# A change to a kernel

A Trainium2 kernel in Tile. Each change is traced through the code before it is run; then its result is given, and at the end why.

## The inputs

From the reference program:

~~~python
D_MODEL = 2048
BATCH = 1
SEQ = 256
DEPTH = 1
D_MIX = D_MODEL
D_SSD = D_MIX // 2
SSD_HEAD_DIM = 64
SSD_HEADS = D_SSD // SSD_HEAD_DIM
SSD_GROUPS = 2
SSD_HEADS_PER_GROUP = SSD_HEADS // SSD_GROUPS
SSD_STATE = 128
SSD_CONV = 5
SSD_CHUNK = 128
SSD_CONV_DIM = D_SSD + 2 * SSD_GROUPS * SSD_STATE
D_POOL = D_MIX - D_SSD
POOL_WINDOWS = (2, 4, 8, 16)
POOL_GROUPS = len(POOL_WINDOWS)
POOL_GROUP_DIM = D_POOL // POOL_GROUPS
D_IN_PROJ = D_SSD + SSD_CONV_DIM + 2 * SSD_HEADS + D_POOL
D_FF = 5632
FFN_CONV = 3
D_PLE = 256
EPS = 1e-6
kernel_name = "hybrid_ssd_pool_convglu_encoder_block"
F32 = jnp.float32
_drawn_inputs = setup_inputs
def setup_inputs(seed: int = 0) -> dict:
    key = jax.random.key(seed)
    ks = jax.random.split(key, 24)
    nrm = lambda k, shape, s: jax.random.normal(k, shape, F32) * s
    gain = lambda k: 1.0 + 0.02 * jax.random.normal(k, (DEPTH, D_MODEL), F32)
    dt0 = jnp.exp(jax.random.uniform(ks[6], (DEPTH, 2, SSD_HEADS), F32,
                                     np.log(1e-3).astype(np.float32), np.log(1e-1).astype(np.float32)))
    dt_bias = dt0 + jnp.log(-jnp.expm1(-dt0))
    return {
        "x": jax.random.normal(ks[0], (BATCH, SEQ, D_MODEL), F32),
        "p": jax.random.normal(ks[1], (DEPTH, BATCH, SEQ, D_PLE), F32),
        "mix_norm_pre": gain(ks[2]),
        "mix_norm_post": gain(ks[3]),
        "w_in": nrm(ks[4], (DEPTH, D_MODEL, D_IN_PROJ), D_MODEL ** -0.5),
        "ssd_conv_w": nrm(ks[5], (DEPTH, SSD_CONV, SSD_CONV_DIM), SSD_CONV ** -0.5),
        "ssd_conv_b": nrm(ks[7], (DEPTH, SSD_CONV_DIM), 0.02),
        "ssd_dt_bias": dt_bias,
        "ssd_a_log": jnp.log(jax.random.uniform(ks[8], (DEPTH, 2, SSD_HEADS), F32, 1.0, 16.0)),
        "ssd_d": 1.0 + 0.1 * jax.random.normal(ks[9], (DEPTH, SSD_HEADS), F32),
        "ssd_norm": 1.0 + 0.02 * jax.random.normal(ks[10], (DEPTH, D_SSD), F32),
        "pool_w": nrm(ks[11], (DEPTH, POOL_GROUPS, POOL_GROUP_DIM, POOL_GROUP_DIM), POOL_GROUP_DIM ** -0.5),
        "pool_scale": 1.0 + 0.1 * jax.random.normal(ks[12], (DEPTH, D_POOL), F32),
        "w_out": nrm(ks[13], (DEPTH, D_MIX, D_MODEL), D_MIX ** -0.5),
        "ffn_norm_pre": gain(ks[14]),
        "ffn_norm_post": gain(ks[15]),
        "w_ffn_up": nrm(ks[16], (DEPTH, D_MODEL, 2 * D_FF), D_MODEL ** -0.5),
        "ffn_conv_w": nrm(ks[17], (DEPTH, FFN_CONV, D_FF), FFN_CONV ** -0.5),
        "ffn_conv_b": nrm(ks[18], (DEPTH, D_FF), 0.02),
        "w_ffn_down": nrm(ks[19], (DEPTH, D_FF, D_MODEL), D_FF ** -0.5),
        "ple_norm_pre": gain(ks[20]),
        "w_ple_gate": nrm(ks[21], (DEPTH, D_MODEL, D_MODEL), D_MODEL ** -0.5),
        "w_ple": nrm(ks[22], (DEPTH, D_PLE, D_MODEL), D_PLE ** -0.5),
        "ple_norm_post": gain(ks[23]),
    }
def setup_inputs(seed=0):
    import zlib
    import numpy as np
    out = dict(_drawn_inputs(seed))
    spreads = {}
    factors = {'mix_norm_pre': 2.885,
     'mix_norm_post': 4.029,
     'ssd_conv_b': 3.502,
     'ssd_norm': 5.457,
     'ffn_norm_pre': 3.78,
     'ffn_norm_post': 18.029,
     'ffn_conv_b': 5.53,
     'ple_norm_pre': 32.761,
     'ple_norm_post': 91.025,
     'ssd_d': 25.444}
    for name, (base, spread) in spreads.items():
        noise = np.random.default_rng([zlib.crc32(name.encode()), seed]).standard_normal(out[name].shape)
        drawn = base * np.exp(spread * noise) if base else spread * noise
        out[name] = __import__('jax').numpy.asarray(drawn.astype(out[name].dtype))
    for name, factor in factors.items():
        out[name] = (out[name] * factor).astype(out[name].dtype)
    return out
~~~

## The kernel

This version passes the check below.

~~~python
from contextlib import ExitStack, nullcontext
import numpy as np
import concourse.bacc as bacc
import concourse.bass as bass
import concourse.tile as tile
from concourse import mybir
from concourse.bass_utils import run_bass_kernel_spmd
from concourse.masks import make_identity
F32 = mybir.dt.float32
F32R = mybir.dt.float32r
AF = mybir.ActivationFunctionType
ALU = mybir.AluOpType
P = 128
L = 256
D = 2048
NK = D // P
DSSD = 1024
H = 16
DFF = 5632
NF = DFF // P
DPLE = 256
WINDOWS = (2, 4, 8, 16)
EPS = 1e-6
NAMES = [
    "x", "p", "mix_norm_pre", "mix_norm_post", "w_in", "ssd_conv_w", "ssd_conv_b", "ssd_dt_bias",
    "ssd_a_log", "ssd_d", "ssd_norm", "pool_w", "pool_scale", "w_out", "ffn_norm_pre",
    "ffn_norm_post", "w_ffn_up", "ffn_conv_w", "ffn_conv_b", "w_ffn_down", "ple_norm_pre",
    "w_ple_gate", "w_ple", "ple_norm_post",
]
V_MIX, V_SCW, V_SCB, V_SN, V_PS, V_FN = 0, 16, 76, 88, 96, 104
V_FCW, V_PN, V_FCB, V_N = 120, 252, 268, 312
def pool_matrix():
    m = np.zeros((len(WINDOWS), L, L), np.float32)
    for gi, k in enumerate(WINDOWS):
        for t in range(L):
            lo, hi = max(t - k // 2, 0), min(t + (k - k // 2), L)
            m[gi, lo:hi, t] = np.float32(1.0) / np.float32(hi - lo)
            m[gi, t, t] -= 1.0
    return m
def build(nc, a, out, tap=None):
    x, p = a["x"][0], a["p"][0, 0]
    w_in, w_out, w_up = a["w_in"][0], a["w_out"][0], a["w_ffn_up"][0]
    w_down, w_gate, w_ple = a["w_ffn_down"][0], a["w_ple_gate"][0], a["w_ple"][0]
    out = out[0]
    tap = tap or (lambda n, ap: None)
    def rows(ap):
        return ap.rearrange("(n p) -> n p", p=P)
    with tile.TileContext(nc) as tc, \
            tc.tile_pool(name="const", bufs=1) as cp, \
            tc.tile_pool(name="weights", bufs=1) as wp, \
            tc.tile_pool(name="pages", bufs=1) as gp, \
            tc.tile_pool(name="small", bufs=1) as sp, \
            ExitStack() as early, \
            tc.tile_pool(name="pmain", bufs=6, space=bass.MemoryType.PSUM) as pm, \
            tc.tile_pool(name="pmisc", bufs=2, space=bass.MemoryType.PSUM) as pc:
        def ins(r):
            return getattr(r, "ins", r)
        def page(name, dtype=F32):
            return gp.tile([P, 2048], dtype, tag="pg", bufs=13, name=name)
        def mid(name, dtype=F32):
            return gp.tile([P, 1024], dtype, tag="mid", bufs=3, name=name)
        def tiny(name, n=2):
            return sp.tile([P, n], F32, tag="tiny", bufs=40, name=name)
        def main(name):
            return [pm.tile([P, 512], F32, tag="main", name=f"{name}_{i}") for i in range(2)]
        def misc(name):
            return pc.tile([P, 512], F32, tag="misc", name=name)
        def mm(o, lhsT, rhs, start, stop):
            nc.tensor.matmul(o, lhsT, rhs, start=start, stop=stop, skip_group_check=True)
        ep = early.enter_context(tc.tile_pool(name="early", bufs=1))
        mhalf = cp.tile([P, 4], F32, name="mhalf")
        nc.gpsimd.memset(mhalf, -0.5)
        ident = cp.tile([P, P], F32, name="ident")
        make_identity(nc, ident)
        nc.scalar.activation(tiny("tables", 1), mhalf[:, 0:1], AF.Exp)
        acc, acc2 = [main(f"dtu{t}") for t in range(2)], main("dtu2")
        warm = acc2[1]
        for i in range(9):
            nc.tensor.transpose(warm[:, :P], ident, ident)
        xt = [page(f"x{t}") for t in range(2)]
        vrow = page("vrow")
        vr = vrow[:, :4 * P].rearrange("p (c f) -> p c f", c=4)
        def vload(eng, ch, r0, src, n):
            eng.dma_start(vr[r0:r0 + n, ch, :], src)
        vload(nc.scalar, 0, 0, rows(a["mix_norm_pre"][0]), 16)
        last = {}
        def load(dst, src, ahead=False):
            with tc.issue_after(last["dma"]) if last and not ahead else nullcontext():
                return ins(nc.sync.dma_start(dst, src))
        def xload(c):
            for t in range(2):
                last["dma"] = load(xt[t][:, c * 512:(c + 1) * 512], x[t * P:(t + 1) * P, c * 512:(c + 1) * 512])
        xload(0)
        vload(nc.gpsimd, 3, 0, a["ssd_conv_w"][0].rearrange("j (n p) -> (j n) p", p=P), 60)
        vload(nc.gpsimd, 3, 60, rows(a["ssd_conv_b"][0]), 12)
        vload(nc.gpsimd, 3, 72, rows(a["ssd_norm"][0]), 8)
        vload(nc.gpsimd, 3, 80, rows(a["pool_scale"][0]), 8)
        vload(nc.gpsimd, 3, 88, rows(a["ffn_norm_pre"][0]), 16)
        vload(nc.gpsimd, 1, 0, a["ffn_conv_w"][0, 0:2].rearrange("j (n p) -> (j n) p", p=P), 88)
        vload(nc.gpsimd, 2, 0, rows(a["ffn_conv_w"][0, 2]), 44)
        vload(nc.gpsimd, 2, 44, rows(a["ple_norm_pre"][0]), 16)
        vload(nc.gpsimd, 2, 60, rows(a["ffn_conv_b"][0]), 44)
        mask = ep.tile([P, 4, P], F32, name="mask")
        nc.gpsimd.dma_start(mask, a["masks"].rearrange("m p f -> p m f"))
        vt = cp.tile([P, V_N], F32, name="vt")
        dtb = ep.tile([P, 32], F32, name="dtb")
        alog = ep.tile([P, 32], F32, name="alog")
        dsk = ep.tile([P, H], F32, name="dsk")
        nc.gpsimd.dma_start(dtb, a["ssd_dt_bias"][0].rearrange("d h -> (d h)").partition_broadcast(P))
        nc.gpsimd.dma_start(alog, a["ssd_a_log"][0].rearrange("d h -> (d h)").partition_broadcast(P))
        nc.gpsimd.dma_start(dsk, a["ssd_d"][0].partition_broadcast(P))
        def vec(i):
            return vt[:, i:i + 1]
        def vturn(ch, c0, n):
            vps = misc(f"vps{ch}")
            nc.tensor.transpose(vps[:, :n], vr[:n, ch, :], ident[:n, :n])
            nc.vector.tensor_copy(vt[:, c0:c0 + n], vps[:, :n])
        vturn(0, 0, 16)
        def split(name, src, nel):
            hi = wp.tile([P, 1056], F32R, tag="whi", bufs=5, name=f"{name}h")
            lo = wp.tile([P, 1056], F32R, tag="wlo", bufs=5, name=f"{name}l")
            last["act"] = ins(nc.scalar.copy(hi[:, :nel], src))
            last["dve"] = ins(nc.vector.tensor_sub(lo[:, :nel], src, hi[:, :nel].bitcast(F32)))
            return hi, lo
        def raw(name, src, a_, b_):
            r = wp.tile([P, 2048], F32, tag="raw", bufs=3, name=name)
            last["dma"] = load(r[:, :a_ * b_].rearrange("p (a b) -> p a b", a=a_), src, True)
            return r
        class Panel:
            def __init__(self, name, nk=NK):
                self.hi = [page(f"{name}h{i}", F32R) for i in range(0, nk, 8)]
                self.lo = [page(f"{name}l{i}", F32R) for i in range(0, nk, 8)]
            def __call__(self, k):
                s = slice((k % 8) * L, (k % 8 + 1) * L)
                return self.hi[k // 8][:, s], self.lo[k // 8][:, s]
        def put(dst, src, scale):
            hi, lo = dst
            return (ins(nc.scalar.activation(hi, src, AF.Identity, scale=scale)),
                    ins(nc.vector.scalar_tensor_tensor(lo, src, scale, hi.bitcast(F32),
                                                       op0=ALU.mult, op1=ALU.subtract)))
        work = []
        def aside():
            for job in (work.pop(0) if work else ()):
                job()
        def token_major(name, w, c0, ks, get, acc, tail=1):
            group, nu = [], len(ks) // 2
            for u in range(nu):
                k0 = ks[2 * u]
                r = raw(f"{name}r{k0}", w[k0 * P:(k0 + 2) * P, c0:c0 + 1024]
                        .rearrange("(k p) c -> p k c", p=P), 2, 1024)
                for j in range(2):
                    group.append((k0 + j, *split(f"{name}{k0}_{j}", r[:, j * 1024:(j + 1) * 1024], 1024)))
                if nu - tail <= u < nu - 1:
                    continue
                order = [(t, n, g, q) for t in range(2) for n in range(2) for g in group for q in range(3)] \
                    if u == nu - 1 else \
                    [(t, n, g, q) for g in group for t in range(2) for q in range(3) for n in range(2)]
                for t, n, (k, wh, wl), q in order:
                    xh, xl = (v[:, t * P:(t + 1) * P] for v in get(k))
                    xx, ww = ((xh, wh), (xh, wl), (xl, wh))[q]
                    mm(acc[t][n], xx, ww[:, n * 512:(n + 1) * 512],
                       k == ks[0] and q == 0, k == ks[-1] and q == 2)
                group = []
                aside()
        def feature_major(name, w, c0, get, acc):
            for u in range(4):
                r = raw(f"{name}r{u}", w[u * 512:(u + 1) * 512, c0:c0 + 512]
                        .rearrange("(k p) c -> p k c", p=P), 4, 512)
                for j in range(2):
                    wh, wl = split(f"{name}{u}_{j}", r[:, j * 1024:(j + 1) * 1024], 1024)
                    for kk in range(2):
                        k = 4 * u + 2 * j + kk
                        xh, xl = get(k)
                        for f in range(4):
                            s = slice(kk * 512 + f * P, kk * 512 + (f + 1) * P)
                            for q, (ww, xx) in enumerate(((wh, xh), (wh, xl), (wl, xh))):
                                mm(acc[f // 2][:, f % 2 * L:(f % 2 + 1) * L], ww[:, s], xx,
                                   k == 0 and q == 0 and f % 2 == 0, k == NK - 1 and q == 2)
                aside()
        def rms(name, parts, scale, n=1):
            base = EPS
            for i, q in enumerate(parts):
                m = tiny(f"{name}m{i}", n)
                nc.gpsimd.tensor_scalar(m, q, scale, base, op0=ALU.mult, op1=ALU.add)
                base = m
            r = tiny(f"{name}r", n)
            nc.gpsimd.tensor_tensor(r, m, mhalf[:, :n], op=ALU.pow)
            return r
        def panel_chunk(name, pan, src, vcol, c):
            first = None
            for k in (4 * c, 4 * c + 2):
                ps = misc(f"{name}t{k}")
                for j in range(2):
                    for t in range(2):
                        nc.tensor.transpose(ps[:, (2 * j + t) * P:(2 * j + t + 1) * P],
                                            src[t][:, (k + j) * P:(k + j + 1) * P], ident)
                for j in range(2):
                    done = put(pan(k + j), ps[:, j * L:(j + 1) * L], vec(vcol + k + j))
                    first = first or done
            return first
        def row_rstd(name, src):
            r = []
            for t in range(2):
                q = tiny(f"{name}q{t}", 1)
                junk = page(f"{name}j{t}")
                nc.scalar.activation(junk, src[t], AF.Square, accum_out=q)
                r.append(rms(f"{name}{t}", [q], 1.0 / D))
            return r
        def along_tokens(name, r):
            rb = sp.tile([P, L], F32, tag="rb", bufs=1, name=name)
            ps = misc(f"{name}p")
            for t in range(2):
                w = mid(f"{name}w{t}")
                nc.vector.tensor_copy(w[:, :P], r[t][:, 0:1].to_broadcast([P, P]))
                mm(ps[:, t * P:(t + 1) * P], w[:, :P], ident, True, True)
            nc.vector.tensor_copy(rb, ps[:, :L])
            return rb
        def times_rows(name, acc, rb):
            o = mid(name)
            for i in range(2):
                nc.vector.tensor_tensor(o[:, i * 512:(i + 1) * 512].rearrange("p (f t) -> p f t", f=2),
                                        acc[i].rearrange("p (f t) -> p f t", f=2),
                                        rb.unsqueeze(1).to_broadcast([P, 2, L]), op=ALU.mult)
            return o
        def conv(name, acc, taps, wcol, wstep, bcol):
            cv = mid(name)
            half = taps // 2
            for f in range(4):
                o, i = cv[:, f * L:(f + 1) * L], acc[:, f * L:(f + 1) * L]
                nc.scalar.activation(o, i, AF.Identity, bias=vec(bcol + f), scale=vec(wcol + half * wstep + f))
                for j in range(taps):
                    d = j - half
                    if d == 0:
                        continue
                    lo, hi = max(0, -d), L - max(0, d)
                    nc.vector.scalar_tensor_tensor(o[:, lo:hi], i[:, lo + d:hi + d], vec(wcol + j * wstep + f),
                                                   o[:, lo:hi], op0=ALU.mult, op1=ALU.add)
            return cv
        hn = Panel("hn")
        front = panel_chunk("hn", hn, xt, V_MIX, 0)
        for i in range(9):
            nc.tensor.transpose(warm[:, :P], xt[1][:, 384:512], ident)
        c_dt = DSSD + 1536
        for u in range(0, NK, 2):
            if u % 4 == 0 and u:
                panel_chunk("hn", hn, xt, V_MIX, u // 4)
            r = [wp.tile([P, 2048], F32, tag="raw", bufs=3, name=f"dtur{u}"), page(f"dtur{u + 1}")]
            for j in range(2):
                last["dma"] = load(r[j][:, :1056], w_in[(u + j) * P:(u + j + 1) * P, c_dt:c_dt + 1056])
            if u % 4 == 0 and u < 12:
                xload(u // 4 + 1)
            for j in range(2):
                k = u + j
                with tc.issue_after(front[0]), tc.issue_after(front[1]):
                    wh, wl = split(f"dtu{k}", r[j][:, :1056], 1056)
                if k == 8:
                    half = last["act"], last["dve"]
                for t in range(2):
                    xh, xl = (v[:, t * P:(t + 1) * P] for v in hn(k))
                    for q, (xx, ww) in enumerate(((xh, wh), (xh, wl), (xl, wh))):
                        for n in range(3):
                            o = acc2[t][:, :352] if n == 2 else acc[t][n][:, :352]
                            mm(o, xx, ww[:, n * 352:(n + 1) * 352], k == 0 and q == 0, k == NK - 1 and q == 2)
        with tc.issue_after(half[0]), tc.issue_after(half[1]):
            rx = row_rstd("rx", xt)
            vturn(3, 16, 104)
            vturn(1, 120, 88)
            vturn(2, 208, 104)
            m_gt, m_lt = (ep.tile([P, P], F32R, name=n) for n in ("m_gt", "m_lt"))
            nc.vector.tensor_copy(m_gt, mask[:, 2, :])
            nc.vector.tensor_copy(m_lt, mask[:, 3, :])
            aneg = ep.tile([P, 32], F32, name="aneg")
            nc.scalar.activation(aneg, alog, AF.Exp)
            nc.gpsimd.tensor_scalar(aneg, aneg, -1.0, None, op0=ALU.mult)
            pt = page("pt")
            nc.gpsimd.dma_start(pt[:, :512].rearrange("p (t c) -> p t c", t=2), p.rearrange("(t p) c -> p t c", p=P))
            pth = cp.tile([P, 2, L], F32R, name="pth")
            ptl = cp.tile([P, 2, L], F32R, name="ptl")
            ps = misc("ptp")
            for k in range(2):
                for t in range(2):
                    nc.tensor.transpose(ps[:, (2 * k + t) * P:(2 * k + t + 1) * P],
                                        pt[:, t * 256 + k * P:t * 256 + (k + 1) * P], ident)
            pflat = ps.rearrange("p (k t) -> p k t", k=2)
            nc.scalar.copy(pth, pflat)
            nc.vector.tensor_sub(ptl, pflat, pth.bitcast(F32))
        pmat = page("pmat")
        load(pmat.rearrange("p (g s t) -> p g s t", g=4, s=2),
             a["pool_matrix"].rearrange("g (s p) t -> p g s t", p=P))
        poolw = page("poolw")
        load(poolw.rearrange("p (g c d) -> p g c d", g=4, c=2),
             a["pool_w"][0].rearrange("g (c p) d -> p g c d", p=P))
        dt = ep.tile([P, 2, 32], F32, name="dt")
        ut = page("u")
        for t in range(2):
            nc.vector.scalar_tensor_tensor(dt[:, t, :], acc[t][0][:, :32], rx[t], dtb, op0=ALU.mult, op1=ALU.add)
            nc.scalar.activation(ut[:, t * 1024:t * 1024 + 320], acc[t][0][:, 32:352], AF.Identity, scale=rx[t])
            nc.vector.tensor_scalar(ut[:, t * 1024 + 320:t * 1024 + 672], acc[t][1][:, :352], rx[t], None,
                                    op0=ALU.mult)
            nc.scalar.activation(ut[:, t * 1024 + 672:(t + 1) * 1024], acc2[t][:, :352], AF.Identity, scale=rx[t])
        rxb = along_tokens("rxb", rx)
        dtf = dt.rearrange("p t h -> p (t h)")
        e1, e2, e3 = (ep.tile([P, 64], F32, name=f"sp{i}") for i in range(3))
        nc.vector.tensor_scalar(e1, dtf, -1.0, None, op0=ALU.mult)
        nc.vector.tensor_tensor(e1, e1, dtf, op=ALU.min)
        nc.scalar.activation(e1, e1, AF.Exp)
        nc.vector.tensor_scalar(e2, e1, 2.0, None, op0=ALU.add)
        nc.vector.reciprocal(e2, e2)
        nc.vector.tensor_mul(e1, e1, e2)
        nc.vector.tensor_mul(e2, e1, e1)
        nc.vector.tensor_scalar(e3, e2, 1.0 / 15.0, None, op0=ALU.mult)
        for c in (13, 11, 9, 7, 5, 3):
            nc.vector.scalar_tensor_tensor(e3, e3, 1.0 / c, e2, op0=ALU.add, op1=ALU.mult)
        nc.vector.scalar_tensor_tensor(e3, e3, 1.0, e1, op0=ALU.add, op1=ALU.mult)
        nc.vector.tensor_scalar(e3, e3, 2.0, None, op0=ALU.mult)
        nc.vector.scalar_tensor_tensor(dtf, dtf, 0.0, e3, op0=ALU.max, op1=ALU.add)
        tap("dt", dtf)
        da = ep.tile([P, 2, 32], F32, name="da")
        dah = ep.tile([P, 2, 32], F32R, name="dah")
        dal = ep.tile([P, 2, 32], F32, name="dal")
        nc.vector.tensor_tensor(da, dt, aneg.unsqueeze(1).to_broadcast([P, 2, 32]), op=ALU.mult)
        nc.vector.tensor_copy(dah, da)
        nc.vector.tensor_sub(dal, da, dah.bitcast(F32))
        dec = ep.tile([P, 4, H], F32, name="dec")
        def decays():
            dps = misc("dps")
            for i, (m, t, d) in enumerate(((2, 0, 0), (3, 1, 1), (0, 1, 0), (1, 0, 1))):
                mm(dps[:, i * H:(i + 1) * H], mask[:, m, :], da[:, t, d * H:(d + 1) * H], True, True)
            nc.scalar.activation(dec.rearrange("p a h -> p (a h)"), dps[:, :64], AF.Exp)
            for d in range(2):
                nc.gpsimd.tensor_mul(dec[:, d, :], dec[:, d, :], dt[:, d, d * H:(d + 1) * H])
        ee = [page(f"E{t}") for t in range(2)]
        steps = {}
        def seg_prep(i):
            t, q = divmod(i, 4)
            ap_ = page(f"ap{i}", F32R).rearrange("p (a h l) -> p a h l", a=4, h=4)
            for j in range(4):
                d, src = j // 2, (dah.bitcast(F32), dal)[j % 2]
                hs = slice(d * H + 4 * q, d * H + 4 * q + 4)
                nc.gpsimd.tensor_tensor(ap_[:, j], src[:, t, hs].unsqueeze(2).to_broadcast([P, 4, P]),
                                        mask[:, d, :].unsqueeze(1).to_broadcast([P, 4, P]), op=ALU.mult)
            steps[i] = ap_
        def seg(i):
            t, q = divmod(i, 4)
            sps, ap_ = misc(f"seg{i}"), steps.pop(i)
            for j in range(4):
                mm(sps, (m_gt, m_lt)[j // 2], ap_[:, j].rearrange("p h l -> p (h l)"), j == 0, j == 3)
            nc.scalar.activation(ee[t][:, q * 512:(q + 1) * 512], sps, AF.Exp)
        cat = Panel.__new__(Panel)
        cat.hi, cat.lo = [None, page("cath1", F32R)], [None, page("catl1", F32R)]
        mixt = page("mixt")
        def pool_mix(g):
            ps = misc(f"mx{g}")
            for c in range(2):
                for s, (t0, t1) in enumerate(((0, P + 8), (P - 8, L))):
                    mm(ps[:, c * L + t0:c * L + t1],
                       ut[:, s * 1024 + g * 256 + c * P:s * 1024 + g * 256 + (c + 1) * P],
                       pmat[:, (2 * g + s) * L + t0:(2 * g + s) * L + t1], s == 0, s == 1)
            nc.vector.tensor_copy(mixt[:, g * 512:(g + 1) * 512], ps)
        def pool_map(g):
            ps = misc(f"pw{g}")
            for d in range(2):
                for c in range(2):
                    mm(ps[:, d * L:(d + 1) * L], poolw[:, (2 * g + c) * 256 + d * P:(2 * g + c) * 256 + (d + 1) * P],
                       mixt[:, (2 * g + c) * L:(2 * g + c + 1) * L], c == 0, c == 1)
            for d in range(2):
                put(cat(8 + 2 * g + d), ps[:, d * L:(d + 1) * L], vec(V_PS + 2 * g + d))
        cbm = page("cbm")[:, :1536].rearrange("p (m g s l) -> p m g s l", m=3, g=2, s=2)
        xs = page("xs")
        def cb(cv, g):
            ps = misc(f"cb{g}")
            for s in range(2):
                mm(ps[:, s * L:(s + 1) * L], cv[:, g * L + s * P:g * L + (s + 1) * P],
                   cv[:, (2 + g) * L:(3 + g) * L], True, True)
            for s in range(2):
                dg = ps[:, s * L + s * P:s * L + (s + 1) * P]
                og = ps[:, s * L + (1 - s) * P:s * L + (2 - s) * P]
                for d in range(2):
                    nc.vector.scalar_tensor_tensor(cbm[:, d, g, s, :], dg, 0.25, mask[:, d, :],
                                                   op0=ALU.mult, op1=ALU.mult)
                nc.scalar.activation(cbm[:, 2, g, s, :], og, AF.Copy, scale=0.25)
        def xs_turn(cv, slab):
            for t in range(2):
                ps = misc(f"xt{slab}{t}")
                for f in range(4):
                    nc.tensor.transpose(ps[:, f * P:(f + 1) * P], cv[:, f * L + t * P:f * L + (t + 1) * P], ident)
                nc.scalar.activation(xs[:, t * 1024 + slab * 512:t * 1024 + (slab + 1) * 512], ps, AF.Copy, scale=0.5)
        def xbc(slab):
            acc = main(f"xbc{slab}")
            feature_major(f"xb{slab}", w_in, DSSD + slab * 512, hn, acc)
            sc = times_rows(f"xr{slab}", acc, rxb)
            cv = conv(f"cv{slab}", sc, 5, V_SCW + 4 * slab, 12, V_SCB + 4 * slab)
            th = mid(f"th{slab}")
            nc.scalar.activation(th, cv, AF.Tanh, scale=0.5)
            nc.vector.scalar_tensor_tensor(cv, th, 1.0, cv, op0=ALU.add, op1=ALU.mult)
            return cv
        def weigh(t, g):
            w = mid(f"w{t}{g}")
            nc.gpsimd.tensor_tensor(w.rearrange("p (h l) -> p h l", h=8),
                                    cbm[:, 1, g, t, :].unsqueeze(1).to_broadcast([P, 8, P]),
                                    dt[:, t, H + 8 * g:H + 8 * g + 8].unsqueeze(2).to_broadcast([P, 8, P]),
                                    op=ALU.mult)
            for h in range(8):
                nc.vector.scalar_tensor_tensor(w[:, h * P:(h + 1) * P], cbm[:, 0, g, t, :],
                                               dt[:, t, 8 * g + h:8 * g + h + 1], w[:, h * P:(h + 1) * P],
                                               op0=ALU.mult, op1=ALU.add)
            es = ee[t][:, g * 1024:(g + 1) * 1024]
            nc.vector.tensor_mul(es, es, w)
        def by_head(ap_, n=H):
            return ap_.rearrange("p (h c) -> p h c", h=n)
        def far(t):
            xd[t] = page(f"xd{t}")[:, :1024]
            nc.gpsimd.tensor_tensor(by_head(xd[t]), by_head(xs[:, t * 1024:(t + 1) * 1024]),
                                    dec[:, t, :].unsqueeze(2).to_broadcast([P, H, 64]), op=ALU.mult)
        def skip(t):
            nc.gpsimd.tensor_tensor(by_head(y[:, t * 1024:(t + 1) * 1024]), by_head(xs[:, t * 1024:(t + 1) * 1024]),
                                    dsk.unsqueeze(2).to_broadcast([P, H, 64]), op=ALU.mult)
        def mix(t, g):
            c0 = t * 1024 + g * 512
            s = 1 - t
            po = misc(f"yo{t}{g}")
            mm(po, cbm[:, 2, g, s, :], xd[s][:, g * 512:(g + 1) * 512], True, True)
            tm = mid(f"ym{t}{g}")[:, :512]
            nc.vector.tensor_tensor(by_head(tm, 8), by_head(po, 8),
                                    dec[:, 2 + s, 8 * g:8 * g + 8].unsqueeze(2).to_broadcast([P, 8, 64]), op=ALU.mult)
            nc.gpsimd.tensor_add(y[:, c0:c0 + 512], y[:, c0:c0 + 512], tm)
            pd = misc(f"yd{t}{g}")
            for h in range(8):
                mm(pd[:, h * 64:(h + 1) * 64], ee[t][:, (8 * g + h) * P:(8 * g + h + 1) * P],
                   xs[:, c0 + h * 64:c0 + (h + 1) * 64], True, True)
            nc.vector.tensor_add(y[:, c0:c0 + 512], y[:, c0:c0 + 512], pd)
        def job(f, *args):
            return lambda: f(*args)
        xd = {}
        work.extend([
            [job(seg_prep, 0)],
            [job(seg_prep, 1), job(pool_mix, 0), job(pool_mix, 1)],
            [job(seg_prep, 2), job(pool_mix, 2), job(pool_mix, 3), job(decays)],
            [job(seg_prep, 3), job(seg, 0)],
        ])
        bc = xbc(2)
        work.extend([
            [job(seg_prep, 4), job(seg, 1), job(pool_map, 0), job(pool_map, 1)],
            [job(seg_prep, 5), job(seg, 2), job(cb, bc, 0), job(cb, bc, 1)],
            [job(seg_prep, 6), job(seg, 3), job(pool_map, 2), job(pool_map, 3)],
            [job(seg_prep, 7), job(seg, 4), job(weigh, 0, 0)],
        ])
        xa = xbc(0)
        work.extend([
            [job(seg, 5), job(weigh, 0, 1)],
            [job(seg, 6), job(xs_turn, xa, 0)],
            [job(seg, 7), job(weigh, 1, 0)],
            [job(weigh, 1, 1)],
        ])
        xb = xbc(1)
        y = page("y")
        work.extend([
            [],
            [],
            [],
            [job(xs_turn, xb, 1)],
            [job(far, 1), job(skip, 0), job(far, 0), job(skip, 1)],
            [job(mix, 0, 0)],
            [job(mix, 0, 1), job(mix, 1, 0)],
            [job(mix, 1, 1)],
        ])
        zacc = [main(f"z{t}") for t in range(2)]
        token_major("z", w_in, 0, list(range(NK)), hn, zacc)
        assert not work
        zt = page("zt")
        rz = [tiny(f"rz{t}", 3) for t in range(2)]
        for t in range(2):
            nc.gpsimd.tensor_scalar(rz[t][:, 0:1], rx[t], 0.5, None, op0=ALU.mult)
            nc.gpsimd.tensor_mul(rz[t][:, 1:2], rz[t][:, 0:1], rz[t][:, 0:1])
            nc.gpsimd.tensor_scalar(rz[t][:, 1:2], rz[t][:, 1:2], 2.0 / DSSD, None, op0=ALU.mult)
            zs = zt[:, t * 1024:(t + 1) * 1024]
            ys = y[:, t * 1024:(t + 1) * 1024]
            ss = tiny(f"ss{t}")
            for g in range(2):
                yg = ys[:, g * 512:(g + 1) * 512]
                zg = zs[:, g * 512:(g + 1) * 512]
                nc.scalar.activation(zg, zacc[t][g], AF.Tanh, scale=rz[t][:, 0:1])
                nc.vector.scalar_tensor_tensor(zg, zg, 1.0, zacc[t][g], op0=ALU.add, op1=ALU.mult)
                nc.vector.tensor_mul(yg, yg, zg)
                nc.scalar.activation(zg, yg, AF.Square, accum_out=ss[:, g:g + 1])
            r = rms(f"yn{t}", [ss], rz[t][:, 1:2], n=2)
            nc.gpsimd.tensor_scalar(r, r, rz[t][:, 0:1], None, op0=ALU.mult)
            for g in range(2):
                yg = ys[:, g * 512:(g + 1) * 512]
                nc.vector.tensor_scalar(yg, yg, r[:, g:g + 1], None, op0=ALU.mult)
        cat.hi[0], cat.lo[0] = page("cath0", F32R), page("catl0", F32R)
        def y_turn(k):
            ps = misc(f"yt{k}")
            for j in range(2):
                for t in range(2):
                    nc.tensor.transpose(ps[:, (2 * j + t) * P:(2 * j + t + 1) * P],
                                        y[:, t * 1024 + (k + j) * P:t * 1024 + (k + j + 1) * P], ident)
            for j in range(2):
                put(cat(k + j), ps[:, j * L:(j + 1) * L], vec(V_SN + k + j))
        work.extend([[], [], [job(y_turn, 0), job(y_turn, 2)], [job(y_turn, 4), job(y_turn, 6)]])
        def gload(name, src):
            g = cp.tile([P, D], F32, tag="gain", name=name)
            load(g, src.partition_broadcast(P))
            return g
        def sublayer(name, w, ks, get, gain, h, vnext):
            mg = [page(f"{name}m{t}") for t in range(2)]
            sq = [[], []]
            for half in range(2):
                acc = [main(f"{name}a{half}{t}") for t in range(2)]
                token_major(f"{name}{half}", w, half * 1024, ks, get, acc)
                for t in range(2):
                    for n in range(2):
                        q = tiny(f"{name}q{t}{half}{n}", 1)
                        junk = sp.tile([P, 512], F32, tag="junk", bufs=1, name=f"{name}j{t}{half}{n}")
                        c = slice(half * 1024 + n * 512, half * 1024 + (n + 1) * 512)
                        b = acc[t][n]
                        nc.scalar.activation(junk, b, AF.Square, accum_out=q)
                        nc.vector.tensor_mul(mg[t][:, c], b, gain[:, c])
                        sq[t].append(q)
            r = [rms(f"{name}{t}", sq[t], 1.0 / D) for t in range(2)]
            pan = Panel(f"{name}x")
            for c in range(4):
                s = slice(c * 512, (c + 1) * 512)
                for t in range(2):
                    nc.vector.scalar_tensor_tensor(h[t][:, s], mg[t][:, s], r[t], h[t][:, s],
                                                   op0=ALU.mult, op1=ALU.add)
                panel_chunk(f"{name}x", pan, h, vnext, c)
            return pan
        def ple(half):
            pl = page(f"pl{half}")
            acc = [main(f"ple{half}{t}") for t in range(2)]
            token_major(f"ple{half}", w_ple, half * 1024, [0, 1], lambda k: (pth[:, k, :], ptl[:, k, :]), acc)
            for t in range(2):
                for n in range(2):
                    nc.scalar.activation(pl[:, t * 1024 + n * 512:t * 1024 + (n + 1) * 512], acc[t][n],
                                         AF.Copy, scale=0.5)
            return pl
        early.close()
        lp = early.enter_context(tc.tile_pool(name="late", bufs=1))
        h = [page(f"h{t}") for t in range(2)]
        for t in range(2):
            load(h[t], x[t * P:(t + 1) * P, :])
        hf = sublayer("wo", w_out, list(range(8, 16)) + list(range(8)), cat, gload("gmix", a["mix_norm_post"][0]), h,
                      V_FN)
        tap("h1", h[0])
        pl = [ple(0)]
        rf = row_rstd("rf", h)
        rfb = along_tokens("rfb", rf)
        hid = [page(f"hid{i}") for i in range(6)]
        for s in range(DFF // 512):
            ga, va = main(f"ga{s}"), main(f"va{s}")
            feature_major(f"ug{s}", w_up, s * 512, hf, ga)
            sc = times_rows(f"gr{s}", ga, rfb)
            cv = conv(f"fc{s}", sc, 3, V_FCW + 4 * s, NF, V_FCB + 4 * s)
            nc.scalar.activation(cv, cv, AF.Gelu_apprx_tanh)
            nc.gpsimd.tensor_tensor(cv.rearrange("p (f t) -> p f t", f=4), cv.rearrange("p (f t) -> p f t", f=4),
                                    rfb.unsqueeze(1).to_broadcast([P, 4, L]), op=ALU.mult)
            feature_major(f"uv{s}", w_up, DFF + s * 512, hf, va)
            for i in range(2):
                c0 = (s % 2) * 1024 + i * 512
                nc.vector.tensor_mul(hid[s // 2][:, c0:c0 + 512], cv[:, i * 512:(i + 1) * 512], va[i])
        tap("hid0", hid[0])
        cur = {}
        def get_hid(k):
            if k % 2 == 0:
                t = lp.tile([P, 1024], F32R, tag="hs", bufs=2, name=f"hs{k}")
                src = hid[k // 8][:, (k % 8) * L:(k % 8 + 2) * L]
                nc.scalar.copy(t[:, :512], src)
                nc.vector.tensor_sub(t[:, 512:], src, t[:, :512].bitcast(F32))
                cur["t"] = t
            o = (k % 2) * L
            return cur["t"][:, o:o + L], cur["t"][:, 512 + o:512 + o + L]
        hcache = {}
        def hid_get(k):
            if k not in hcache:
                hcache.clear()
                k0 = k - k % 2
                hcache[k0], hcache[k0 + 1] = get_hid(k0), get_hid(k0 + 1)
            return hcache[k]
        hp = sublayer("dn", w_down, list(range(NF)), hid_get, gload("gffn", a["ffn_norm_post"][0]), h, V_PN)
        tap("h2", h[0])
        pl.append(ple(1))
        rp = row_rstd("rp", h)
        rh = [tiny(f"rh{t}", 1) for t in range(2)]
        for t in range(2):
            nc.gpsimd.tensor_scalar(rh[t], rp[t], 0.5, None, op0=ALU.mult)
        gple = gload("gple", a["ple_norm_post"][0])
        vg = [page(f"vg{t}") for t in range(2)]
        sq = [[], []]
        ro = {}
        def finish(t, cs):
            if t not in ro:
                ro[t] = rms(f"go{t}", sq[t], 1.0 / D)
            r = ro[t]
            for c in cs:
                s = slice(c * 512, (c + 1) * 512)
                if c == 2:
                    nc.scalar.activation(vg[t][:, s], vg[t][:, s], AF.Identity, scale=r)
                    nc.gpsimd.tensor_add(vg[t][:, s], vg[t][:, s], h[t][:, s])
                else:
                    nc.vector.scalar_tensor_tensor(vg[t][:, s], vg[t][:, s], r, h[t][:, s],
                                                   op0=ALU.mult, op1=ALU.add)
                nc.sync.dma_start(out[t * P:(t + 1) * P, s], vg[t][:, s])
        for half in range(2):
            acc = [main(f"gt{half}{t}") for t in range(2)]
            token_major(f"gt{half}", w_gate, half * 1024, list(range(NK)), hp, acc, 1 + half)
            for t in range(2):
                for n in range(2):
                    c = slice(half * 1024 + n * 512, half * 1024 + (n + 1) * 512)
                    th = mid(f"gth{half}{t}{n}")
                    v = th[:, :512]
                    nc.scalar.activation(v, acc[t][n], AF.Tanh, scale=rh[t])
                    nc.vector.scalar_tensor_tensor(v, v, 1.0, pl[half][:, t * 1024 + n * 512:t * 1024 + (n + 1) * 512],
                                                   op0=ALU.add, op1=ALU.mult)
                    q = tiny(f"gq{t}{half}{n}", 1)
                    nc.scalar.activation(th[:, 512:], v, AF.Square, accum_out=q)
                    nc.vector.tensor_mul(vg[t][:, c], v, gple[:, c])
                    sq[t].append(q)
                    if half == 1 and (t, n) == (1, 0):
                        finish(0, (3,))
                if half == 1:
                    finish(t, (0, 1, 2) if t == 0 else (0, 2, 1, 3))
def constants():
    j = np.arange(P)[:, None]
    l = np.arange(P)[None, :]
    masks = np.stack([j <= l, j >= l, j > l, j < l]).astype(np.float32)
    return {"masks": masks, "pool_matrix": pool_matrix()}
def kernel(**inputs):
    nc = bacc.Bacc("TRN2", target_bir_lowering=False, num_devices=1)
    arrays = {n: np.ascontiguousarray(inputs[n]) for n in NAMES}
    arrays.update(constants())
    aps = {n: nc.dram_tensor(n, v.shape, mybir.dt.from_np(v.dtype), kind="ExternalInput").ap()
           for n, v in arrays.items()}
    out = nc.dram_tensor("out", (1, L, D), F32, kind="ExternalOutput").ap()
    build(nc, aps, out)
    r = run_bass_kernel_spmd(nc, [arrays], core_ids=[0])
    return r.results[0]["out"]
~~~

## The check

Each version is built for the chip and then run in the instruction-level simulator with its race detector on. The run must end, and the outputs must be finite and agree with the reference within bounds. A version can fail by a data race, a semaphore race, a deadlock, NaN or inf, wrong values, a read of memory that it has not written, or a refusal by the build. The simulator fills memory that was never written with NaN and refuses most reads of bytes that still belong to an earlier tile. Tile gives a tile its slot at its first write; tiles of one tag take their slots in the order in which the code first writes them, while other ready work may be reordered; a deadlock over slots is found when the kernel is built. The race detector takes semaphore waits and drains, with what follows from them, as order. Queue order serves between TensorE's matmuls and transposes, except in the row-tile case below; on another engine it does not order a compute instruction's write after an earlier compute instruction's read, whatever the distance. It also counts as data races, when nothing orders them, two engines on one PSUM bank and 32-partition quadrant, reads included; two matmuls from different row tiles of one tiling mode into one bank and quadrant; and two Pool instructions in which different Q7 cores both read or both write the same 16 partitions, the cores being counted from each operand's start partition. A wait on an engine's compute instruction covers its earlier compute instructions. Most reads of SBUF or PSUM bytes last written under another tensor's name are refused, padding included.

## Change 1, to the kernel above

~~~diff
--- before.py
+++ after.py
@@ -87,10 +87,10 @@
         def load(dst, src, ahead=False):
             with tc.issue_after(last["dma"]) if last and not ahead else nullcontext():
                 return ins(nc.sync.dma_start(dst, src))
-        def xload(c):
+        def xload(c0, c1):
             for t in range(2):
-                last["dma"] = load(xt[t][:, c * 512:(c + 1) * 512], x[t * P:(t + 1) * P, c * 512:(c + 1) * 512])
-        xload(0)
+                last["dma"] = load(xt[t][:, c0:c1], x[t * P:(t + 1) * P, c0:c1])
+        xload(0, 256)
         vload(nc.gpsimd, 3, 0, a["ssd_conv_w"][0].rearrange("j (n p) -> (j n) p", p=P), 60)
         vload(nc.gpsimd, 3, 60, rows(a["ssd_conv_b"][0]), 12)
         vload(nc.gpsimd, 3, 72, rows(a["ssd_norm"][0]), 8)
@@ -239,7 +239,7 @@
         hn = Panel("hn")
         front = panel_chunk("hn", hn, xt, V_MIX, 0)
         for i in range(9):
-            nc.tensor.transpose(warm[:, :P], xt[1][:, 384:512], ident)
+            nc.tensor.transpose(warm[:, :P], xt[1][:, 128:256], ident)
         c_dt = DSSD + 1536
         for u in range(0, NK, 2):
             if u % 4 == 0 and u:
@@ -247,8 +247,10 @@
             r = [wp.tile([P, 2048], F32, tag="raw", bufs=3, name=f"dtur{u}"), page(f"dtur{u + 1}")]
             for j in range(2):
                 last["dma"] = load(r[j][:, :1056], w_in[(u + j) * P:(u + j + 1) * P, c_dt:c_dt + 1056])
+                if u + j == 0:
+                    xload(256, 512)
             if u % 4 == 0 and u < 12:
-                xload(u // 4 + 1)
+                xload((u + 4) * P, (u + 8) * P)
             for j in range(2):
                 k = u + j
                 with tc.issue_after(front[0]), tc.issue_after(front[1]):
@@ -348,7 +350,10 @@
             nc.scalar.activation(ee[t][:, q * 512:(q + 1) * 512], sps, AF.Exp)
         cat = Panel.__new__(Panel)
         cat.hi, cat.lo = [None, page("cath1", F32R)], [None, page("catl1", F32R)]
-        mixt = page("mixt")
+        mixt = page("mixth", F32R), page("mixtl", F32R)
+        pwh, pwl = page("poolwh", F32R), page("poolwl", F32R)
+        nc.scalar.copy(pwh, poolw)
+        nc.vector.tensor_sub(pwl, poolw, pwh.bitcast(F32))
         def pool_mix(g):
             ps = misc(f"mx{g}")
             for c in range(2):
@@ -356,13 +361,17 @@
                     mm(ps[:, c * L + t0:c * L + t1],
                        ut[:, s * 1024 + g * 256 + c * P:s * 1024 + g * 256 + (c + 1) * P],
                        pmat[:, (2 * g + s) * L + t0:(2 * g + s) * L + t1], s == 0, s == 1)
-            nc.vector.tensor_copy(mixt[:, g * 512:(g + 1) * 512], ps)
+            xh, xl = (v[:, g * 512:(g + 1) * 512] for v in mixt)
+            nc.scalar.copy(xh, ps)
+            nc.vector.tensor_sub(xl, ps, xh.bitcast(F32))
         def pool_map(g):
             ps = misc(f"pw{g}")
             for d in range(2):
                 for c in range(2):
-                    mm(ps[:, d * L:(d + 1) * L], poolw[:, (2 * g + c) * 256 + d * P:(2 * g + c) * 256 + (d + 1) * P],
-                       mixt[:, (2 * g + c) * L:(2 * g + c + 1) * L], c == 0, c == 1)
+                    s = slice((2 * g + c) * 256 + d * P, (2 * g + c) * 256 + (d + 1) * P)
+                    xh, xl = (v[:, (2 * g + c) * L:(2 * g + c + 1) * L] for v in mixt)
+                    for q, (ww, xx) in enumerate(((pwh, xh), (pwh, xl), (pwl, xh))):
+                        mm(ps[:, d * L:(d + 1) * L], ww[:, s], xx, c == 0 and q == 0, c == 1 and q == 2)
             for d in range(2):
                 put(cat(8 + 2 * g + d), ps[:, d * L:(d + 1) * L], vec(V_PS + 2 * g + d))
         cbm = page("cbm")[:, :1536].rearrange("p (m g s l) -> p m g s l", m=3, g=2, s=2)
@@ -619,7 +628,7 @@
                     if half == 1 and (t, n) == (1, 0):
                         finish(0, (3,))
                 if half == 1:
-                    finish(t, (0, 1, 2) if t == 0 else (0, 2, 1, 3))
+                    finish(t, (0, 1, 2) if t == 0 else (0, 1, 2, 3))
 def constants():
     j = np.arange(P)[:, None]
     l = np.arange(P)[None, :]
~~~

### Trace

1. The hunks in order.
   - `xload(c)` becomes `xload(c0, c1)`. The opening call loads columns 0:256 of `xt[0]` and `xt[1]` instead of 0:512.
   - The second warm-up loop reads `xt[1][:, 128:256]` instead of 384:512.
   - In the dtu loop, `xload(256, 512)` is emitted after the first `w_in` load, and the later calls become `xload((u + 4) * P, (u + 8) * P)`.
   - One page `mixt` becomes `mixth` and `mixtl`. Pages `poolwh` and `poolwl` are added and filled from `poolw` by ScalarE and VectorE. All are in tag `pg`, 13 slots.
   - `pool_mix` evacuates as a hi/lo pair, and `pool_map` runs three F32R products per (d, c) into one `misc` bank.
   - The last `finish` order for t=1 becomes (0, 1, 2, 3).

2. Column coverage of the loads. The opening call gives 0:256 and the loop at u=0, j=0 gives 256:512. Then u=0 gives 512:1024, u=4 gives 1024:1536, u=8 gives 1536:2048, and u=12 is excluded by `u < 12`. All 2048 columns are written once.

3. Are they written before they are read? `front = panel_chunk("hn", hn, xt, V_MIX, 0)` stands before the loop. Inside, `for k in (4 * c, 4 * c + 2)` with c=0 gives k=0 and k=2, and the transposes read `src[t][:, (k + j) * P:(k + j + 1) * P]`. For k=2 these are columns 256:384 and 384:512. The only writer of those columns, `xload(256, 512)`, is traced later, inside the loop. Tile takes dependencies in trace order, so the DMA becomes a write after that read and the read has no producer. The transposes for k=2 therefore read bytes never written. This fault would be met in the simulator if a program were produced.

4. Does that inversion itself make a cycle? The late DMA waits for the transposes. The `front` instructions come from k=0, since `first = first or done` keeps the first pair, and they depend only on columns 0:256 and `vt`. There is no cycle here; the fault stays an unwritten read. The warm-up read 128:256 lies inside the opening load and is sound.

5. The operands of the pool hunk. `nc.scalar.copy(pwh, poolw)` writes F32R in SBUF, as `split` does; `tensor_sub(pwl, poolw, pwh.bitcast(F32))` has two SBUF inputs starting at partition 0. In `pool_mix` the subtract has one PSUM input, `ps`, and one SBUF input, so the limit of one PSUM tensor input is kept. Both operands of the new matmuls are F32R, and each output is 256 columns in one bank.

6. Accumulation flags in `pool_map`: start at c=0, q=0 and stop at c=1, q=2. The start for d=1 clears the bits of the whole bank after the d=0 group has ended. The Trainium skill, in "PSUM — Partial Sum Buffer", says `first_mm` clears bits and not data, so the finished d=0 half stands.

7. Now the `pg` slots, 13, claimed at the first write in code order. By the start of xbc(2) the pages of `xt`, `vrow`, `pt`, the odd `dtur` weights and the junk pages have had their last reads. Live: four `hn` pages (read until the z projection), `pmat`, `poolw`, `u`: 7. The new copies claim `poolwh` and `poolwl`: 9. `poolw` is read only by them now, so it is released: 8.

8. xbc(2), one work list after each u of `feature_major`:
   - u=0: `ap0`, 9.
   - u=1: `ap1`, 10; `pool_mix(0)` claims `mixth` and `mixtl`, 12.
   - u=2: `ap2`, 13; `pool_mix(3)` is the last reader of `pmat` and `u`, so 11.
   - u=3: `ap3`, 12; `seg(0)` releases `ap0`, 11, then claims `E0`, 12.
   Live after this: hn×4, `poolwh`, `poolwl`, `mixth`, `mixtl`, `ap1`, `ap2`, `ap3`, `E0`.

9. xbc(0), u=0 list: `[job(seg_prep, 4), job(seg, 1), job(pool_map, 0), job(pool_map, 1)]`. `ap4` claims the 13th slot. `seg(1)` releases `ap1`: 12. `pool_map(0)` reaches `put(cat(8), ...)`: the ScalarE half first writes `cath1`, 13, and the VectorE half first writes `catl1`, which is a 14th page.

10. Can something be released without `catl1`? The 13 holders are hn×4, `poolwh`, `poolwl`, `mixth`, `mixtl`, `ap2`, `ap3`, `ap4`, `E0`, `cath1`.
    - The `hn` pages wait for much later projections.
    - The pool pages wait for `pool_map(3)`, whose results also go through `catl1`.
    - `E0` and `cath1` have late readers.
    - Only the `ap` pages remain: `ap2` is released by `seg(2)`, `ap3` by `seg(3)`, `ap4` by `seg(4)`.

11. Could `seg(2)` run ahead? Its inputs `ap2`, `m_gt`, `m_lt` and its output `E0` are ready. It needs a `misc` bank, `sps = misc(f"seg{i}")`, and the tag has two. The order of first writes in `misc` is seg1, `pw0`, `pw1`, seg2. `pw0` is read by the subtract that writes `catl1`, so it stays held. `pw1` takes the other bank, and its `put(cat(10), ...)` also writes `catl1`, so it is held too. `seg(2)` comes third and waits for one of them. The cycle is `catl1` → `ap2` release → `seg(2)` → `misc` bank → `pw0`/`pw1` → `catl1`. It closes.

12. Is the count sound against the passing code? Formerly the same point held hn×4, `poolw`, `mixt`, `ap2`, `ap3`, `ap4`, `E0`: 10, so `cath1` and `catl1` made 12. Later `ap5` made 13, `seg(2)` left 12, and `cbm` made 13. `ap6` then waited for `ap3`, released by `seg(3)`, whose bank did not depend on `ap6`. So the old program fits, and the two extra net pages at this point (three new pages less the early release of `poolw`) exhaust the slots.

13. The remaining hunk: `finish(1, (0, 1, 2, 3))` touches disjoint column slices, each with its own DMA out; every `vg` slice is written before. It is sound.

14. Ranking. Two faults are found. The unwritten columns 256:512 would be met when the simulator executes the first panel chunk. The slot cycle over `catl1`, `ap2` and the two `misc` banks is forced by the first-write order in both tags and is found while the kernel is being built, before any instruction is simulated. The forecast is that the build stops with a deadlock over slots.

Verdict before the run: it deadlocks (chance of passing: 2 in 100).

### Result

The version deadlocked.

~~~text
DeadlockException: Deadlock detected!
Tile catl1_698 (needed by I-1115, InstTensorScalarPtr from kernel.py::139) is waiting for a slot of tag 'pg' of pool 'pages' (bufs=13); all of that tag's slots are held by E0_695, ap2_907, ap3_992, ap4_1090, cath1_697, hnh0_127, hnh8_128, hnl0_129, hnl8_130, mixth_699, mixtl_700, poolwh_701, poolwl_702.
Tile seg2_1198 (needed by I-1199, InstMatmult from kernel.py::69) is waiting for a slot of tag 'misc' of pool 'pmisc' (bufs=2); all of that tag's slots are held by pw0_1101, pw1_1118.
Tile z4_1h_1835 (needed by I-1837, InstTensorCopy from kernel.py::122) is waiting for a slot of tag 'whi' of pool 'weights' (bufs=5); all of that tag's slots are held by z0_0h_1763, z0_1h_1767, z2_0h_1797, z2_1h_1801, z4_0h_1831.
Tile z1_0_1759 (needed by I-1777, InstMatmult from kernel.py::69) is waiting for a slot of tag 'main' of pool 'pmain' (bufs=6); all of that tag's slots are held by xbc0_0_1030, xbc0_1_1031, xbc1_0_1432, xbc1_1_1433, z0_0_1757, z0_1_1758.
Tile zr10_1949 (needed by I-1950, InstDMACopy from kernel.py::89) is waiting for a slot of tag 'raw' of pool 'weights' (bufs=3); all of that tag's slots are held by zr4_1829, zr6_1863, zr8_1909.
If the tiles on a line above must be live at the same time, raise bufs= for their tag or give some of them another tag.
  line 644, in kernel: build(nc, aps, out)
  line 48, in build: with tile.TileContext(nc) as tc, \
~~~

## Trying a fix

Steps 9 to 11 found it: `catl1_698` is the 14th `pg` page of 13, while `seg2_1198` waits behind `pw0_1101` and `pw1_1118` in `misc`. Short-lived `mid` tiles can replace `mixth_699` and `mixtl_700`. Step 3's hidden unwritten columns 256:512 are mended too.

~~~diff
--- before.py
+++ after.py
@@ -238,16 +238,18 @@
             return cv
         hn = Panel("hn")
+        c_dt = DSSD + 1536
+        r0 = wp.tile([P, 2048], F32, tag="raw", bufs=3, name="dtur0")
+        last["dma"] = load(r0[:, :1056], w_in[0:P, c_dt:c_dt + 1056])
+        xload(256, 512)
         front = panel_chunk("hn", hn, xt, V_MIX, 0)
         for i in range(9):
             nc.tensor.transpose(warm[:, :P], xt[1][:, 128:256], ident)
-        c_dt = DSSD + 1536
         for u in range(0, NK, 2):
             if u % 4 == 0 and u:
                 panel_chunk("hn", hn, xt, V_MIX, u // 4)
-            r = [wp.tile([P, 2048], F32, tag="raw", bufs=3, name=f"dtur{u}"), page(f"dtur{u + 1}")]
+            r = [wp.tile([P, 2048], F32, tag="raw", bufs=3, name=f"dtur{u}") if u else r0, page(f"dtur{u + 1}")]
             for j in range(2):
-                last["dma"] = load(r[j][:, :1056], w_in[(u + j) * P:(u + j + 1) * P, c_dt:c_dt + 1056])
-                if u + j == 0:
-                    xload(256, 512)
+                if u + j:
+                    last["dma"] = load(r[j][:, :1056], w_in[(u + j) * P:(u + j + 1) * P, c_dt:c_dt + 1056])
             if u % 4 == 0 and u < 12:
                 xload((u + 4) * P, (u + 8) * P)
@@ -351,5 +353,5 @@
         cat = Panel.__new__(Panel)
         cat.hi, cat.lo = [None, page("cath1", F32R)], [None, page("catl1", F32R)]
-        mixt = page("mixth", F32R), page("mixtl", F32R)
+        mixt = {}
         pwh, pwl = page("poolwh", F32R), page("poolwl", F32R)
         nc.scalar.copy(pwh, poolw)
@@ -362,5 +364,6 @@
                        ut[:, s * 1024 + g * 256 + c * P:s * 1024 + g * 256 + (c + 1) * P],
                        pmat[:, (2 * g + s) * L + t0:(2 * g + s) * L + t1], s == 0, s == 1)
-            xh, xl = (v[:, g * 512:(g + 1) * 512] for v in mixt)
+            mixt[g] = mid(f"mixt{g}", F32R)
+            xh, xl = mixt[g][:, :512], mixt[g][:, 512:]
             nc.scalar.copy(xh, ps)
             nc.vector.tensor_sub(xl, ps, xh.bitcast(F32))
@@ -370,5 +373,5 @@
                 for c in range(2):
                     s = slice((2 * g + c) * 256 + d * P, (2 * g + c) * 256 + (d + 1) * P)
-                    xh, xl = (v[:, (2 * g + c) * L:(2 * g + c + 1) * L] for v in mixt)
+                    xh, xl = (mixt[g][:, o + c * L:o + (c + 1) * L] for o in (0, 512))
                     for q, (ww, xx) in enumerate(((pwh, xh), (pwh, xl), (pwl, xh))):
                         mm(ps[:, d * L:(d + 1) * L], ww[:, s], xx, c == 0 and q == 0, c == 1 and q == 2)
@@ -445,12 +448,12 @@
             [job(seg_prep, 0)],
             [job(seg_prep, 1), job(pool_mix, 0), job(pool_mix, 1)],
-            [job(seg_prep, 2), job(pool_mix, 2), job(pool_mix, 3), job(decays)],
-            [job(seg_prep, 3), job(seg, 0)],
+            [job(seg_prep, 2), job(pool_map, 0), job(pool_map, 1), job(pool_mix, 2), job(pool_mix, 3), job(decays)],
+            [job(seg_prep, 3), job(pool_map, 2), job(pool_map, 3), job(seg, 0)],
         ])
         bc = xbc(2)
         work.extend([
-            [job(seg_prep, 4), job(seg, 1), job(pool_map, 0), job(pool_map, 1)],
+            [job(seg_prep, 4), job(seg, 1)],
             [job(seg_prep, 5), job(seg, 2), job(cb, bc, 0), job(cb, bc, 1)],
-            [job(seg_prep, 6), job(seg, 3), job(pool_map, 2), job(pool_map, 3)],
+            [job(seg_prep, 6), job(seg, 3)],
             [job(seg_prep, 7), job(seg, 4), job(weigh, 0, 0)],
         ])
~~~

`pg` now peaks at 13 when `catl1` is written beside `ap0`, `ap1` and `ap2`; `pool_mix(3)` then frees `pmat` and `u`, and `pool_map(3)` frees both weight copies. At most two `mixt` tiles occupy `mid`, and their last reads are traced before `sc`, `cv` and `th` are first written. Columns 256:512 gain a producer before their first read. The remaining risk is a miscount around the moved maps, since the simulator has not yet run this version; it looks small. Chance of passing: 88 in 100.

The patched version passed the check.

The pass confirms that the combined patch clears the slot cycle, and no unwritten read is reported with the x load moved; neither hunk was run alone, and the patched version was not run on a chip. It cures the fault and keeps the F32R products and the split load. It gives up the whole-page `mixt` pair: pool tiles now share the three `mid` slots, and all four `pool_map` jobs move into `xbc(2)`.

## Why change 1 failed

The rule comes from the check's text: a tile takes its slot at its first write, and tiles of one tag are first written in code order. The last uses that would free a slot therefore have to be able to run without the tile that waits for it, through every tag on the way. Before the change, one `mixt` page and `poolw` itself left room for both halves of `cat`, so the `misc` banks always drained.

The second fault has its own rule: dependencies follow trace order, so a load traced after a read cannot feed it. The single 512-column load ahead of `front` had covered this.

On a chip. The build stops while the instructions are being ordered, so no program exists and nothing reaches a chip.

The trace in hindsight. Steps 8 to 11 decided it, and step 12's comparison with the passing code holds: a net gain of two pages exhausts the slots. Step 3's second fault was hidden because the build stopped first. The patched version traces the first `w_in` load and `xload(256, 512)` ahead of `front`, so those columns have a producer. No run showed that fault by itself.

To carry over. When a change adds tiles to a shared tag, or moves their first writes or last uses, count the live tiles at each later first write, and check whether an instruction that would free a slot needs, in that tag or any other, a slot held by a tile whose own last use waits for the first one.
